# A change to a kernel

A Trainium2 kernel in raw Bass. Each change is traced through the code before it is run; then its result is given, and at the end why.

## The inputs

From the reference program:

~~~python
D_MODEL = 2048
BATCH = 1
SEQ = 256
DEPTH = 2
N_A_LAYERS = DEPTH // 2
N_B_LAYERS = DEPTH - N_A_LAYERS
Q_BLOCK = 128
ROPE_THETA = 10000.0
NORM_EPS = 1e-6
MLA_HEADS = 12
MLA_NOPE_DIM = 128
MLA_ROPE_DIM = 64
MLA_V_DIM = 128
Q_LORA_RANK = 512
KV_LORA_RANK = 512
DIFF_HEADS = 6
DIFF_HEAD_DIM = 128
DIFF_V_DIM = 2 * DIFF_HEAD_DIM
MEM_TOKENS = 256
MEM_HEADS = 4
MEM_HEAD_DIM = 128
D_FF = 5632
CONV_WIDTH = 3
A_IN_WIDTH = Q_LORA_RANK + KV_LORA_RANK + MLA_ROPE_DIM + MEM_HEADS * MEM_HEAD_DIM
B_IN_WIDTH = DIFF_HEADS * 2 * DIFF_HEAD_DIM + MEM_HEADS * MEM_HEAD_DIM
A_OUT_WIDTH = MLA_HEADS * MLA_V_DIM + MEM_HEADS * MEM_HEAD_DIM
B_OUT_WIDTH = DIFF_HEADS * DIFF_V_DIM + MEM_HEADS * MEM_HEAD_DIM
SHARED_KV_WIDTH = DIFF_HEADS * (2 * DIFF_HEAD_DIM + DIFF_V_DIM)
kernel_name = 'hybrid_mla_diffattn_yoco_convffn'
~~~

The reference program's inputs, by name, type and shape:

~~~text
x: float32 [1, 256, 2048]
mem: float32 [1, 256, 2048]
positions: int32 [1, 256]
a_attn_norm_pre: float32 [1, 2048]
a_w_in: float32 [1, 2048, 1600]
a_q_norm: float32 [1, 512]
a_w_uq: float32 [1, 512, 2304]
a_kv_norm: float32 [1, 512]
a_w_ukv: float32 [1, 512, 3072]
a_mem_norm: float32 [1, 2048]
a_w_mem_kv: float32 [1, 2048, 1024]
a_w_o: float32 [1, 2048, 2048]
a_attn_norm_post: float32 [1, 2048]
shared_kv_norm: float32 [2048]
shared_w_kv: float32 [2048, 3072]
b_attn_norm_pre: float32 [1, 2048]
b_w_in: float32 [1, 2048, 2048]
b_lambda_q1: float32 [1, 128]
b_lambda_k1: float32 [1, 128]
b_lambda_q2: float32 [1, 128]
b_lambda_k2: float32 [1, 128]
b_subln: float32 [1, 256]
b_mem_norm: float32 [1, 2048]
b_w_mem_kv: float32 [1, 2048, 1024]
b_w_o: float32 [1, 2048, 2048]
b_attn_norm_post: float32 [1, 2048]
ffn_norm_pre: float32 [2, 2048]
ffn_w_in: float32 [2, 2048, 11264]
ffn_conv_w: float32 [2, 3, 11264]
ffn_conv_b: float32 [2, 11264]
ffn_w_out: float32 [2, 5632, 2048]
ffn_norm_post: float32 [2, 2048]
~~~

## The kernel

This version passes the check below. Parts that the changes do not touch are left out, as marked.

~~~python
import math
from contextlib import ExitStack
import numpy as np
import concourse.bass as bass
from concourse import mybir
P = 128
F32 = mybir.dt.float32
F32R = mybir.dt.float32r
BF16 = mybir.dt.bfloat16
I32 = mybir.dt.int32
ALU = mybir.AluOpType
ACT = mybir.ActivationFunctionType
AX = mybir.AxisListType.X
S = 256
# ... lines 15 to 18 left out
AH, NOPE, RD = 12, 128, 64
# ... lines 20 to 30 left out
R = 4
OUT_PIECES = (((0, 1024), (1024, 1536), (1536, 2048)),
              ((0, 512), (512, 1024), (1024, 1536), (1536, 2048)))
HOLD = R
AHEAD = 3
# ... lines 36 to 64 stand in the diff
            unit(half, p)
            gaps = PAIRS - 1
            for step in between[len(between) * p // gaps:len(between) * (p + 1) // gaps]:
                plain(*step)
        unit_ends.append(len(entries))
        for step in first[-REST:]:
            plain(*step)
        ends.append(len(entries))
        for step in second[-TAILS[half]:]:
            plain(*step)
        ends.append(len(entries))
    return entries, raws, ends, unit_starts, unit_ends
# ... lines 77 to 101 stand in the diff
KVLAT, KVLAT_T = QLAT + DSTEPS, QLAT_T + 1
KVW = LORA + RD
QMEM, QMEM_T = KVLAT + KC, KVLAT_T + 1
UQ, UQ_T = QMEM + DSTEPS, QMEM_T + 1
UKV, UKV_T = UQ + 6 * LSTEPS, UQ_T + 6
OA, OA_T = UKV + 6 * LSTEPS, UKV_T + 6
IN0, IN0_T = OA + 4 * DSTEPS, OA_T + 4
OUT0, OUT0_T = IN0 + 2 * FJ * DSTEPS, IN0_T + 2 * FJ
SKV, SKV_T = OUT0 + OSTEPS, OUT0_T + 4
BQ, BQ_T = SKV + BH * DSTEPS, SKV_T + BH
OB, OB_T = BQ + 4 * DSTEPS, BQ_T + 4
IN1, IN1_T = OB + 4 * DSTEPS, OB_T + 4
OUT1, OUT1_T = IN1 + 2 * FJ * DSTEPS, IN1_T + 2 * FJ
# ... lines 115 to 140 left out
KV_HEADS = 4
CHUNKED = 3
WARM_BANK = 2
TURN_BANK = (7, 6, 4)
# ... lines 145 to 151 left out
PT_BANK_B, OUT_BANK_B = 4, 6
FREE_B = (5, 7)
def groups_before(phase, kind=None):
# ... lines 155 to 157 left out
def score_bank_b(t, j):
    if t == BH - 1:
        return FREE_B[j]
# ... lines 161 to 174 stand in the diff
    if s >= OUT1:
        return OUT1, s - OUT1, UNITS
    return None
def val(const, per, i):
    return const if i is None else i * per + const
def program(nc, x_in, mem_in, positions, inv_freq, w, vec, out):
    with ExitStack() as ctx:
        sem = lambda name: ctx.enter_context(nc.semaphore(name))
        base = 16512
        def at(name, shape, dt, offset):
            return nc.alloc_sbuf_tensor_at(name, shape, dt, offset=base + offset)
        KB = 1024
        X0, XT0, RING0, KVB0, H0, M0 = 0, 16 * KB, 48 * KB, 96 * KB, 104 * KB, 192 * KB
        x = at("x", [P, TT, D], F32, X0)
        xT = at("xT", [P, 2, KC, S], F32R, XT0)
        xT_hi, xT_lo = xT[:, 0], xT[:, 1]
        w_raw = at("w_raw", [P, R, 1024], F32, RING0)
        w_hi = at("w_hi", [P, R, 1024], F32R, RING0 + 16 * KB)
        w_lo = at("w_lo", [P, R, 1024], F32R, RING0 + 32 * KB)
        w_sum = at("w_sum", [P, R, 1024], F32, RING0 + 32 * KB)
# ... lines 195 to 205 stand in the diff
        y_f = at("y_f", [P, TT, D], F32, XT0)
        fold_kept, fold_now = y_f[:, :, 1536:2048], y_f[:, :, 1024:1536]
        gain_f = at("gain_f", [P, D], F32, XT0 + 16 * KB)
        kmT_b = at("kmT_b", [P, MH, M], F32, KVB0)
        vm_b = at("vm_b", [P, 2, MH, P], F32, KVB0 + 4 * KB)
# ... lines 211 to 218 left out
        turns = at("turns", [P, 2, TT, 96], F32, KVB0 + KB)
# ... lines 220 to 287 left out
        def uq_columns(buffer, s, rotary, sorted_):
            a = buffer[:, s % R, 0:768]
            if sorted_:
                a = a[:, KV_HEADS * P:] if rotary else a[:, 0:KV_HEADS * P]
                return a.rearrange("p (h n) -> p h n", h=KV_HEADS)
            a = a.rearrange("p (h n) -> p h n", h=KV_HEADS)
# ... lines 294 to 310 stand in the diff
            raw = w_raw[:, s % R, :].rearrange("p (h k n) -> p k h n", k=2, n=P)[:, kind]
            cols = slice(KV_HEADS * P * kind, KV_HEADS * P * (kind + 1))
            hi, lo = (b[:, s % R, cols].rearrange("p (h n) -> p h n", n=P) for b in (w_hi, w_lo))
            return raw, hi, lo
# ... lines 315 to 318 left out
        def gain_row(s, c):
            return GAIN_ROWS["shared" if s < BQ else "b_pre"] + 2 * ((s - SKV) % DSTEPS) + c
# ... lines 321 to 327 stand in the diff
        mem_landed = [sem(f"mem_landed{k}") for k in range(len(MEM_PIECES))]
        x_landed = [sem(f"x_landed{t}") for t in range(TT)]
# ... lines 330 to 341 left out
        lo_ready = sem("lo_ready")
        step_used = sem("step_used")
# ... lines 344 to 388 left out
        h_hi = sem("h_hi")
        h_lo = sem("h_lo")
# ... lines 391 to 397 stand in the diff
        folded = sem("folded")
# ... lines 399 to 405 stand in the diff
        for m in range(MH):
            ITEMS_A += [("mem", m)] + [("mla", 3 * m + k) for k in range(3)]
# ... lines 408 to 412 left out
        view = {k: v.rearrange("(c p) n -> p c n", p=P) for k, v in w.items()}
# ... lines 414 to 416 left out
        def _(sp):
            def load(s, src, per=0, i=None, width=1024):
                if s >= R:
                    sp.wait_ge(lo_ready, val(s - R + 1, per, i))
                dst = w_raw[:, s % R, 0:width]
                sp.dma_start(dst.rearrange("p (c n) -> p c n", c=src.shape[1]), src)\
                    .then_inc(w_landed[s % R], 16)
            def tile(s0, name, steps, n0, per=0, i=None, width=512, first=0):
                cols = slice(n0, n0 + width) if i is None else bass.ds(n0, width)
# ... lines 426 to 443 left out
            def mem_piece(k):
                a, z = MEM_PIECES[k]
                sp.dma_start(mem[:, :, a:z], mem_in.rearrange("(t p) n -> p t n", p=P)[:, :, a:z])\
                    .then_inc(mem_landed[k], 16)
            def rope_inputs():
                sp.dma_start(lam_rows[:, :, :].rearrange("p k n -> p (k n)"),
                             vec["lambda"].partition_broadcast(P)).then_inc(rope_landed, 16)
                sp.dma_start(freq[:, :], inv_freq.partition_broadcast(P)).then_inc(rope_landed, 16)
                for t in range(TT):
                    sp.dma_start(pos_i[:, t:t + 1],
# ... lines 454 to 469 stand in the diff
            mem_weights(MEMB, "b_w_mem_kv")
            tile(QLAT, "a_w_in", DSTEPS, 0)
            for c in range(KC):
                load(KVLAT + c, view["a_w_in"][:, c:c + 1, LORA:LORA + KVW], width=KVW)
            tile(QMEM, "a_w_in", DSTEPS, 2 * LORA + RD)
            for j in range(AH // KV_HEADS):
                for c in range(KV_STEPS):
                    load(UQ + j * KV_STEPS + c, view["a_w_uq"][:, c:c + 1, 768 * j:768 * (j + 1)],
# ... lines 478 to 500 left out
            for t in range(TT):
                for a, z in OUT_PIECES[t]:
                    stored += 1
                    sp.wait_ge(x_piece, PIECES_OUT + stored)
                    sp.dma_start(out[t * P:(t + 1) * P, a:z], x[:, t, a:z])\
                        .then_inc(out_stored, 16)
            sp.wait_ge(out_stored, 16 * stored)
        @blk.gpsimd
        def _(pool):
# ... lines 510 to 518 left out
            def causal_rows(no):
                nc.gpsimd.memset(mask_row[:, :], 0.0).then_inc(mask_zeroed, 1)
                pool.wait_ge(mask_zeroed, no)
# ... lines 522 to 534 left out
            def gain_rows_of(name, dst, step):
                pool.wait_ge(step_used, step)
                pool.dma_start(dst[:, :], vec[name].partition_broadcast(P)).then_inc(gain_landed, 16)
            def x_leaves(pieces, s_in):
                for q in range(4):
                    pool.wait_ge(x_piece, pieces)
                    pool.wait_ge(step_used, s_in + 1 + 2 * q)
                    pool.dma_start(x_kept[:, :, 512 * q:512 * (q + 1)],
# ... lines 543 to 560 stand in the diff
            pool.wait_ge(step_used, SKV + 2 * DSTEPS)
            pool.dma_start(kmT_b[:, :, :].rearrange("p h m -> p (h m)"), km_kept)\
                .then_inc(kv_back, 16)
            pool.wait_ge(step_used, SKV + 3 * DSTEPS)
            pool.dma_start(vm_b[:, :, :, :].rearrange("p u h n -> p (u h n)"), vm_kept)\
# ... lines 566 to 572 stand in the diff
            def release(tile_no, per=0, i=None):
                if tile_no >= 2:
                    pe.wait_ge(pair_act, val(tile_no - 1, per, i))
                    pe.wait_ge(pair_dve, val(tile_no - 1, per, i))
            def product(s0, steps, tile_no, xhi, xlo, parts, width=512, chunks=2, per=0, i=None,
                        per_t=0, first_chunk=0, late=(), after=None, hold=0, lead=0, turn_done=None,
                        between=None, free_after=None):
# ... lines 580 to 582 left out
                turns = [(k, [part]) for part in parts for k in early]
                turns += [(k, parts) for k in range(lead, steps - hold)]
                turns += [(k, [part]) for part in parts for k in held]
                for k, parts_now in turns:
                    single = k in early or k in held
                    part_no = parts.index(parts_now[0]) if single else None
                    if part_no in (None, 0):
                        pe.wait_ge(lo_ready, val(s0 + k + 1, per, i))
                    for step, part, semaphore, value in late:
                        if k == step and part == part_no:
                            pe.wait_ge(semaphore, value)
                    slot = (s0 + k) % R
                    for c in range(chunks):
# ... lines 596 to 600 left out
                        for mode, bank, o0, on, tok, cols in parts_now:
                            dst = ps[:, bank if bank >= 4 else pair + bank, o0:o0 + on]
                            first = n_ch == 0 and bank not in seen
                            seen.add(bank)
                            last = n_ch == steps * chunks - 1
# ... lines 606 to 636 left out
            def merged_product(s0, tile_no, base, per=0, i=None, per_t=0, late=(), after=None,
                               bank_free=()):
                release(tile_no, per_t, i)
                for k in range(DSTEPS):
                    pe.wait_ge(lo_ready, val(s0 + k + 1, per, i))
                    for step, semaphore, value in late:
                        if k == step:
                            pe.wait_ge(semaphore, value)
                    slot = (s0 + k) % R
# ... lines 646 to 956 left out
            def first_mem_product():
                banks, begun = ((0, 1), (2, 3)), set()
                for k in range(KC):
# ... lines 960 to 962 left out
                    if k < CHUNKED:
# ... lines 964 to 973 left out
                        pe.wait_ge(lo_ready, MEMA + k + 1)
                        mm = value_product(banks[1], wl, xh, begun)
                    else:
                        pe.wait_ge(lo_ready, MEMA + k + 1)
# ... lines 978 to 1056 left out
            def out_product(s0, t0, layer, h_done, turn_done=None):
                begun = set()
                def terms(bank, xh, xl, wh, wl):
                    for q, (st, mv) in enumerate(((xh, wh), (xh, wl), (xl, wh))):
                        mm = nc.tensor.matmul(ps[:, bank, :], st, mv,
                                              start=bank not in begun and q == 0, stop=False,
                                              skip_group_check=True)
                    begun.add(bank)
                    return mm
                def plain(e, k, pair, tokens):
                    wh, wl, _ = out_slot(e)
                    for c in range(2):
                        cols = slice(512 * c, 512 * (c + 1))
                        for t in tokens:
# ... lines 1071 to 1116 stand in the diff
                    held = range(last - (HOLD if half else 0), last)
                    for e in range(OUT_ENDS[2 * half], held.start):
                        pe.wait_ge(lo_ready, s0 + e + 1)
                        plain(e, OUT_ENTRIES[e][2], 0, range(TT)).then_inc(step_used, 1)
                    for t in range(TT):
                        for e in held:
                            if t == 0:
                                pe.wait_ge(lo_ready, s0 + e + 1)
# ... lines 1125 to 1132 left out
            def ffn_in(s_in, t_in, pieces, rstd_no):
# ... lines 1134 to 1152 left out
                def between(k):
# ... lines 1154 to 1178 left out
            def last_ffn_in(s_in, t_in, rstd_no):
# ... lines 1180 to 1184 left out
                def both_halves(k, banks_now, tok=every):
                    slot = (s_in + k) % R
# ... lines 1187 to 1195 left out
                def high_half(k, banks_now):
                    slot = (s_in + k) % R
# ... lines 1198 to 1272 left out
                def terms(k, t, x_part, w_part):
                    slot = (SKV + k) % R
                    for c in range(2):
                        mm = nc.tensor.matmul(ps[:, pair + t, :], x_part[:, 2 * k + c, tok_t[t]],
                                              w_part[:, slot, 512 * c:512 * (c + 1)],
                                              start=t not in started, stop=False,
                                              skip_group_check=True)
                        started.add(t)
                    return mm
# ... lines 1282 to 1409 left out
            last_ffn_in(IN1, IN1_T, 4)
            out_product(OUT1, OUT1_T, 1, h_count[0])
        @blk.scalar
        def _(act):
            n_split = [0]
            count = {"tr": 0, "ss": 0, "held": 0, "part": 0, "bank": 0}
            def out_split(s):
# ... lines 1417 to 1437 stand in the diff
                    out_split(s)
                    return
# ... lines 1440 to 1446 stand in the diff
                    for rotary in (False, True):
                        a = nc.scalar.activation(uq_columns(w_hi, s, rotary, True),
                                                 uq_columns(w_raw, s, rotary, False), ACT.Copy)
                    a.then_inc(hi_ready, 1)
                    return
                if i is None and s < QLAT:
                    row = mem_gain_row(s)
                    for c in kept_kinds(s):
                        raw, hi, _ = kv_columns(s, c)
# ... lines 1456 to 1460 left out
                if i is None and UKV <= s < OA:
                    for c in range(2):
                        raw, hi, _ = kv_columns(s, c)
# ... lines 1464 to 1466 left out
                if i is None and gain_in_split(s):
                    for c in range(2):
                        cols, row = slice(512 * c, 512 * (c + 1)), gain_row(s, c)
# ... lines 1470 to 1515 left out
            def mem_hi(g):
                count["tr"] += 1
                act.wait_ge(tr_ready, count["tr"])
                nc.scalar.activation(mT_hi[:, 2 * g:2 * g + 2, :].rearrange("p c m -> p (c m)"),
                                     ps[:, 4 + g % 4, :], ACT.Copy).then_inc(tr_hi, 1)
# ... lines 1521 to 1798 left out
            def hand_over_to_last_ffn(last_tile, s_in, gain):
                def hi(g, t=None):
# ... lines 1801 to 1803 left out
                    for c in range(2):
                        ch = 2 * g + c
                        src = ps[:, 4 + g % 4, 256 * c:256 * (c + 1)]
# ... lines 1807 to 1836 left out
            def hand_over_to_skv(last_tile):
                def hi(g, t=None):
# ... lines 1839 to 1841 left out
                    src = ps[:, 4 + g % 4, :].rearrange("p (c n) -> p c n", c=2)
# ... lines 1843 to 1866 left out
            def ffn_epilogues(layer, s_in, t_in, g_count):
                splits_to(s_in + CUT)
                def correction(i, j):
                    act.wait_ge(step_used, val(s_in + (j + 1) * DSTEPS, 2 * DSTEPS, i))
                    nc.scalar.activation((u_gate, u_value)[j][:, :, :],
                                         ps[:, 4 * j:4 * j + 4, S:2 * S], ACT.Copy).then_inc(pair_act, 1)
                def first_tap(i, j):
                    act.wait_ge(u_ready, val(2 * g_count + j + 1, 2, i))
# ... lines 1875 to 1881 left out
                def gate(i):
                    act.wait_ge(pair_dve, val(t_in + 1, 2, i))
                    nc.scalar.activation(scratch[:, 0], scratch[:, 0],
                                         ACT.Gelu_apprx_tanh).then_inc(gate_ready, 1)
                def hi_half(i):
                    act.wait_ge(h_ready, val(g_count + 1, 1, i))
# ... lines 1888 to 1900 stand in the diff
                            for k in range(DSTEPS):
                                split(s_in + j * DSTEPS + k + CUT, 2 * DSTEPS, i)
                                ahead = k + CUT + 1 - DSTEPS
# ... lines 1904 to 1976 left out
            nc.scalar.activation(qmT_b[:, 0:2, :].rearrange("p h s -> p (h s)"),
                                 ps[:, 2 * ((BQ_T + 3) % 2), :], ACT.Copy).then_inc(pair_act, 1)
# ... lines 1979 to 2008 left out
        def _(dve):
# ... lines 2010 to 2016 left out
            def out_split(s):
                s0, e, units = out_entry(s)
                kind, _, p, r = OUT_ENTRIES[e]
                hi, lo, sums_now = out_slot(e)
# ... lines 2021 to 2054 stand in the diff
                    return
                if i is not None or s >= CHUNKED:
                    dve.wait_ge(hi_ready, val(s + 1, per, i))
                if i is None and UQ <= s < UKV:
                    for rotary in (False, True):
                        d = nc.vector.tensor_tensor(
                            uq_columns(w_lo, s, rotary, True), uq_columns(w_raw, s, rotary, False),
                            uq_columns(w_hi, s, rotary, True).bitcast(F32), ALU.subtract)
                    d.then_inc(lo_ready, 1)
                    return
                if i is None and s < QLAT:
                    row = mem_gain_row(s)
                    for c in kept_kinds(s):
                        if s < CHUNKED:
                            dve.wait_ge((chunk_hi, hi_ready)[c], s + 1)
                        raw, hi, lo = kv_columns(s, c)
# ... lines 2071 to 2075 left out
                    d.then_inc(lo_ready, 1)
                    return
                if i is None and UKV <= s < OA:
                    for c in range(2):
                        raw, hi, lo = kv_columns(s, c)
                        d = nc.vector.tensor_tensor(lo, raw, hi.bitcast(F32), ALU.subtract)
                    d.then_inc(lo_ready, 1)
                    return
                if i is None and gain_in_split(s):
                    for c in range(2):
                        cols, row = slice(512 * c, 512 * (c + 1)), gain_row(s, c)
# ... lines 2087 to 2090 left out
                    d.then_inc(lo_ready, 1)
                    return
                if i is None and KVLAT <= s < QMEM:
# ... lines 2094 to 2097 left out
                    d.then_inc(lo_ready, 1)
                    return
                nc.vector.tensor_tensor(w_lo[:, s % R, :], w_raw[:, s % R, :],
                                        w_hi[:, s % R, :].bitcast(F32), ALU.subtract)\
                    .then_inc(lo_ready, 1)
# ... lines 2103 to 2572 left out
            def hand_over_to_skv(stage):
                piece, last_tile = stage
                p = SKV_PIECES
                def lo(g, t=None):
# ... lines 2577 to 2579 left out
                    src = ps[:, 4 + g % 4, :].rearrange("p (c n) -> p c n", c=2)
# ... lines 2581 to 2616 left out
            def ffn_epilogues(layer, s_in, t_in, g_count):
                before = linked[0]
                def corrected(i, j, links):
                    dve.wait_ge(pair_act, val(t_in + j + 1, 2, i))
# ... lines 2621 to 2626 left out
                def other_taps(i, j, links):
                    dve.wait_ge(tap_ready, val(2 * g_count + j + 1, 2, i))
# ... lines 2629 to 2639 left out
                def gate_times_value(i, links):
                    dve.wait_ge(pair_dve, val(t_in + 2, 2, i))
                    dve.wait_ge(gate_ready, val(g_count + 1, 1, i))
# ... lines 2643 to 2649 left out
                    nc.vector.tensor_tensor(blocks[:, :, 0, 1, :], blocks[:, :, 0, 1, :],
                                            blocks[:, :, 1, 1, :], ALU.subtract).then_inc(h_ready, 1)
                def lo_half(i):
                    dve.wait_ge(h_hi, val(g_count + 1, 1, i))
                    hs = bass.ds(i * 4, 4)
                    nc.vector.tensor_tensor(hT_lo[:, hs, :], scratch[:, 1], hT_hi[:, hs, :].bitcast(F32),
                                            ALU.subtract).then_inc(h_lo, 1)
                forms = scratch[:, 0].rearrange("p a (b n) -> p a b n", b=2)
                blocks = scratch[:, 1].rearrange("p (b c) (t n) -> p b c t n", c=2, t=TT)
                def even_forms(i, links):
                    dve.wait_ge(h_ready, val(g_count + 1, 1, i))
                    link(nc.vector.tensor_tensor(forms[:, 1], blocks[:, :, 0, 1, :],
                                                 blocks[:, :, 0, 0, :], ALU.subtract), i * links)
                    nc.vector.tensor_tensor(forms[:, 2], forms[:, 1], blocks[:, :, 1, 0, :],
                                            ALU.add).then_inc(s_sums, 1)
# ... lines 2665 to 2675 stand in the diff
                        for j in range(2):
                            for k in range(DSTEPS):
                                split(s_in + j * DSTEPS + k + CUT, 2 * DSTEPS, i)
                                ahead = k + CUT + 1 - DSTEPS
# ... lines 2680 to 2810 left out
    for layer in range(2):
# ... lines 2812 to 2846 left out
~~~

## The check

Each version is built for the chip and then run in the instruction-level simulator with its race detector on. The run must end, and the outputs must be finite and agree with the reference within bounds. A version can fail by a data race, a semaphore race, a deadlock, NaN or inf, wrong values, a read of memory that it has not written, or a refusal by the build. The simulator fills memory that was never written with NaN and refuses most reads of bytes that still belong to an earlier tile.

## Change 1, to the kernel above

~~~diff
--- before.py
+++ after.py
@@ -36,29 +36,32 @@
 CUT = 9
 LATE = 2
 LEAD = R
-PAIRS = 8
+PAIRS = 12
 DSTEPS = KC // 2
 LSTEPS = LORA // P // 2
 FSTEPS = FC // 2
 FJ = F // 512
-LEADS = (CUT, 5)
-REST, TAILS = 3, (4, 8)
+LEADS, REST, TAILS = (CUT, 4), 3, (4, 7)
 def out_order():
     entries, raws = [], []
+    def load(kind, tile, k, e, unit_no=None):
+        raws.append((kind, tile, k, e, unit_no))
+        return len(raws) - 1
     def plain(tile, k):
-        entries.append(("plain", tile, k, len(raws)))
-        raws.append((tile, k, "entry", len(entries) - 1))
+        e = len(entries)
+        entries.append(("plain", tile, k, load("plain", tile, k, e)))
     def unit(half, p):
-        r = len(raws)
-        entries.extend((kind, 2 * half, p, r) for kind in ("left", "corner", "odd", "even"))
-        for tile in (2 * half, 2 * half + 1):
-            raws.append((tile, p, "unit", half * PAIRS + p))
+        e, no = len(entries), half * PAIRS + p
+        for n, kind in enumerate(("left", "corner", "odd")):
+            entries.append((kind, 2 * half, p, load(kind, 2 * half, p, e + n, no)))
+        entries.append(("even", 2 * half, p, None))
     ends, unit_ends, unit_starts = [], [], []
     ks = range(PAIRS, FSTEPS)
     for half in range(2):
         first, second = ([(2 * half + j, k) for k in ks] for j in range(2))
-        between = first[LEADS[half]:-REST] + second[:-TAILS[half]]
-        for step in first[:LEADS[half]]:
+        steps = first[:-REST] + second[:-TAILS[half]]
+        between = steps[LEADS[half]:]
+        for step in steps[:LEADS[half]]:
             plain(*step)
         unit_starts.append(len(entries))
         for p in range(PAIRS):
@@ -77,25 +80,28 @@
 OUT_ENTRIES, OUT_RAWS, OUT_ENDS, UNIT_STARTS, UNIT_ENDS = out_order()
 OSTEPS = len(OUT_ENTRIES)
 EXTRA = OSTEPS - len(OUT_RAWS)
-WIDE = 100
-def out_slots():
-    slots, users, last = [], [], {k: k - R for k in range(R)}
-    last[R] = -1
-    for e in range(OSTEPS):
-        slot = e % R
-        turn = e - UNIT_STARTS[0]
-        if 0 <= turn < WIDE:
-            turn = turn % (R + 1)
-            slot = (UNIT_STARTS[0] + turn - 1) % R if turn else R
+SLOTS = R + 2
+def turns(n, last_wide):
+    wide = (last_wide - CUT) // 12 * 12
+    slots, users, uses, last = [], [], [], {k: k - R for k in range(R)}
+    count = [0] * SLOTS
+    for e in range(n):
+        slot, turn = e % R, e - CUT
+        if 0 <= turn < wide:
+            slot = R + turn % SLOTS if turn % SLOTS < 2 else (CUT + turn % SLOTS - 2) % R
+        count[slot] += 1
         slots.append(slot)
-        users.append(last[slot])
+        users.append(last.get(slot))
+        uses.append(count[slot])
         last[slot] = e
-    assert all(slots[e] == e % R for e in list(range(CUT)) + list(range(OSTEPS - R, OSTEPS)))
-    assert EXTRA % R == 0 and OSTEPS % R == 0
-    return slots, users
-OUT_SLOTS, OUT_USERS = out_slots()
+    assert all(slots[e] == e % R for e in list(range(CUT)) + list(range(n - R, n)))
+    assert n % R == 0
+    return slots, users, uses, CUT + wide, n // R - count[0]
+OUT_SLOTS, OUT_USERS, _, SLOTS_END, _ = turns(OSTEPS, OSTEPS - R)
+RAW_SLOTS, RAW_USERS, RAW_USES, RAWS_END, DIVERTED = turns(len(OUT_RAWS), len(OUT_RAWS) - R)
+X_FREE = max(SLOTS_END, max(raw[3] for raw in OUT_RAWS[:RAWS_END]) + 1)
 UNITS = 2 * PAIRS
-PAIR_ENDS = [e + 1 for e in range(OUT_ENDS[1], OSTEPS) if OUT_ENTRIES[e][0] == "even"]
+UNIT_DONE = [e + 1 for e in range(OSTEPS) if OUT_ENTRIES[e][0] == "even"]
 MEMA, MEMA_T = 0, 0
 MEMB, MEMB_T = MEMA + 2 * DSTEPS, MEMA_T + 2
 QLAT, QLAT_T = MEMB + 2 * DSTEPS, MEMB_T + 2
@@ -161,14 +167,15 @@
     if t >= BH:
         return 2 - 2 * (BQ_T % 2) + t % 2
     return (2 - 2 * (BQ_T % 2) if t < 2 else 2 * (BQ_T % 2)) + j
-def raw_no(s):
-    if s < OUT0:
-        return s
+def raw_use(s):
     if s < SKV:
-        return OUT0 + OUT_ENTRIES[s - OUT0][3]
-    if s < OUT1:
-        return s - EXTRA
-    return OUT1 - EXTRA + OUT_ENTRIES[s - OUT1][3]
+        return s // R + 1
+    return (s - EXTRA) // R + 1 - DIVERTED
+def raw_landed(s0, r):
+    if RAW_SLOTS[r] < R:
+        return raw_use(s0) - 1 + RAW_USES[r]
+    return (s0 == OUT1) * RAW_USES[len(RAW_USES) - 1 - RAW_SLOTS[::-1].index(RAW_SLOTS[r])] \
+        + RAW_USES[r]
 def out_entry(s):
     if OUT0 <= s < SKV:
         return OUT0, s - OUT0, 0
@@ -195,11 +202,16 @@
         w5_hi = at("w5_hi", [P, 1024], F32R, XT0 + 24 * KB)
         w5_lo = at("w5_lo", [P, 1024], F32R, XT0 + 28 * KB)
         w5_sum = at("w5_sum", [P, 1024], F32, XT0 + 28 * KB)
-        raw_blocks = w_raw[:, :, :].rearrange("p r (a n) -> p (r a) n", a=2)
-        s32_hi = at("s32_hi", [P, PAIRS // 2, 512], F32R, X0)
-        s32_lo = at("s32_lo", [P, PAIRS // 2, 512], F32R, X0 + 8 * KB)
-        s4_hi = at("s4_hi", [P, PAIRS // 2, 256], F32R, KVB0)
-        s4_lo = at("s4_lo", [P, PAIRS // 2, 256], F32R, KVB0 + 4 * KB)
+        x_raw = at("x_raw", [P, 2, 1024], F32, X0)
+        w6_hi = at("w6_hi", [P, 1024], F32R, X0 + 8 * KB)
+        w6_lo = at("w6_lo", [P, 1024], F32R, X0 + 12 * KB)
+        w6_sum = at("w6_sum", [P, 1024], F32, X0 + 12 * KB)
+        s_new = at("s_new", [P, 2, 3, 2, P], F32R, KVB0)
+        s_now = at("s_now", [P, 2, 2, 3, P], F32R, KVB0)
+        s_kept = [nc.dram_tensor(f"s_kept{k}", (PAIRS, P, 2, 3, P), F32R, kind="Internal").ap()
+                  for k in range(2)]
+        odd_kept = [nc.dram_tensor(f"odd_kept{k}", (UNITS, P, 2, 512), F32, kind="Internal").ap()
+                    for k in range(2)]
         km_kept = nc.dram_tensor("km_kept", (P, MH * M), F32, kind="Internal").ap()
         vm_kept = nc.dram_tensor("vm_kept", (P, MH * M), F32, kind="Internal").ap()
         x_kept = nc.dram_tensor("x_kept", (P, TT, D), F32, kind="Internal").ap()
@@ -294,17 +306,13 @@
             return a[:, :, P:P + RD] if rotary else a[:, :, 0:P]
         def out_slot(e):
             slot = OUT_SLOTS[e]
-            if slot == R:
-                return w5_hi[:, :], w5_lo[:, :], w5_sum[:, :]
+            if slot >= R:
+                return ((w5_hi[:, :], w5_lo[:, :], w5_sum[:, :]),
+                        (w6_hi[:, :], w6_lo[:, :], w6_sum[:, :]))[slot - R]
             return w_hi[:, slot], w_lo[:, slot], w_sum[:, slot]
-        def unit_blocks(r):
-            left, right = 2 * (r % R), 2 * ((r + 1) % R)
-            outer = slice(left, left + 4, 3) if left < right else slice(right + 1, left + 1, 5)
-            return (raw_blocks[:, outer, :], raw_blocks[:, left + 1], raw_blocks[:, right],
-                    raw_blocks[:, right + 1])
-        def odd_columns(r):
-            low, high = slice(0, 512), slice(512, 1024)
-            return (low, high) if r % R < R - 1 else (high, low)
+        def raw_slot(r):
+            slot = RAW_SLOTS[r]
+            return w_raw[:, slot] if slot < R else x_raw[:, slot - R]
         def mem_gain_row(s):
             return GAIN_ROWS["a_mem" if s < MEMB else "b_mem"] + (s - MEMA) % KC
         def kv_columns(s, kind):
@@ -321,7 +329,7 @@
         def gain_in_split(s):
             return SKV <= s < OB
         ps = ctx.enter_context(nc.psum_tensor("ps", [P, 8, 512], F32))
-        w_landed = [sem(f"w_landed{k}") for k in range(R)]
+        w_landed = [sem(f"w_landed{k}") for k in range(SLOTS)]
         gains_landed = sem("gains_landed")
         conv_landed = sem("conv_landed")
         rope_landed = sem("rope_landed")
@@ -391,7 +399,10 @@
         s_sums = sem("s_sums")
         s_hi = sem("s_hi")
         s_lo = sem("s_lo")
-        odd_sums = sem("odd_sums")
+        odd_copied = sem("odd_copied")
+        odd_summed = sem("odd_summed")
+        s_stored = sem("s_stored")
+        s_landed = sem("s_landed")
         even_sum = sem("even_sum")
         unit_sums = sem("unit_sums")
         fold_copied = sem("fold_copied")
@@ -399,7 +410,6 @@
         x_spilled = sem("x_spilled")
         x_back = sem("x_back")
         kv_summed = sem("kv_summed")
-        kv_spilled = sem("kv_spilled")
         kv_back = sem("kv_back")
         ostd_ready = sem("ostd_ready")
         ITEMS_A = []
@@ -454,16 +464,27 @@
                                  positions[t * P:(t + 1) * P].rearrange("(p a) -> p a", a=1))\
                         .then_inc(rope_landed, 16)
             def out_weights(s_out, name, layer):
-                for r, (j, k, _, _) in enumerate(OUT_RAWS):
-                    if r < R:
-                        sp.wait_ge(lo_ready, s_out + r - R + 1)
-                    elif OUT_RAWS[r - R][2] == "entry":
-                        sp.wait_ge(lo_ready, s_out + OUT_RAWS[r - R][3] + 1)
+                for r, (kind, j, k, _, no) in enumerate(OUT_RAWS):
+                    before = RAW_USERS[r]
+                    if before is None:
+                        sp.wait_ge(x_spilled, 64 * (layer + 1))
+                        if layer == 1:
+                            sp.wait_ge(step_used, s_out)
+                    elif before < 0 or OUT_RAWS[before][0] in ("plain", "odd"):
+                        e = before if before < 0 else OUT_RAWS[before][3]
+                        sp.wait_ge(lo_ready, s_out + e + 1)
                     else:
-                        sp.wait_ge(unit_sums, layer * UNITS + OUT_RAWS[r - R][3] + 1)
-                    sp.dma_start(w_raw[:, r % R, :].rearrange("p (c n) -> p c n", c=2),
-                                 view[name][:, 2 * k:2 * k + 2, 512 * j:512 * (j + 1)])\
-                        .then_inc(w_landed[r % R], 16)
+                        sp.wait_ge(unit_sums, layer * UNITS + OUT_RAWS[before][4] + 1)
+                    dst = raw_slot(r)
+                    if kind == "odd":
+                        sp.wait_ge(odd_summed, 32 * (layer * PAIRS + no // 2 + 1))
+                        src = odd_kept[layer][no].rearrange("p a n -> p (a n)")
+                    elif kind == "corner":
+                        dst, src = dst[:, 0:512], view[name][:, 2 * k + 1, 512 * (j + 1):512 * (j + 2)]
+                    else:
+                        dst = dst.rearrange("p (c n) -> p c n", c=2)
+                        src = view[name][:, 2 * k:2 * k + 2, 512 * j:512 * (j + 1)]
+                    sp.dma_start(dst, src).then_inc(w_landed[RAW_SLOTS[r]], 16)
             sp.dma_start(gain_rows[0:N_GAIN, :], vec["gains"]).then_inc(gains_landed, 16)
             mem_piece(0)
             mem_weights(MEMA, "a_w_mem_kv")
@@ -543,18 +564,58 @@
                                    x[:, :, 512 * q:512 * (q + 1)]).then_inc(x_spilled, 16)
             def x_returns(s_out):
                 for q in range(4):
-                    pool.wait_ge(step_used, s_out + PAIR_ENDS[2 * q + 1])
+                    pool.wait_ge(step_used, s_out + X_FREE + q)
                     pool.dma_start(x[:, :, 512 * q:512 * (q + 1)],
                                    x_kept[:, :, 512 * q:512 * (q + 1)]).then_inc(x_back, 16)
+            def odd_part(layer, n):
+                g, part = n // 4, n % 4
+                half, p = 2 * g // PAIRS, 2 * g % PAIRS
+                chunk, tile, a, op = ((0, 0, 0, None), (1, 1, 1, None), (0, 1, 0, ALU.add),
+                                      (0, 1, 1, ALU.add))[part]
+                src = view[f"ffn_w_out{layer}"][:, 2 * p + chunk:2 * p + chunk + 3:2,
+                                                512 * (2 * half + tile):512 * (2 * half + tile + 1)]
+                dst = odd_kept[layer][2 * g:2 * g + 2, :, a, :].rearrange("u p n -> p u n")
+                if op is None:
+                    pool.dma_start(dst, src).then_inc(odd_copied, 16)
+                else:
+                    pool.wait_ge(odd_copied, 32 * (layer * PAIRS + g + 1))
+                    pool.dma_start(dst, src, accum_op=op).then_inc(odd_summed, 16)
+            def forms_leave(layer, i):
+                pool.wait_ge(s_lo, layer * (PAIRS // 2) + i + 1)
+                for b in range(2):
+                    pool.dma_start(s_kept[layer][2 * i + b], s_new[:, :, :, b, :])\
+                        .then_inc(s_stored, 16)
+            def beside_input(layer, s_in):
+                n = 0
+                for i in range(1, FJ):
+                    for at_step in (1, 4, 7, 10, 13):
+                        pool.wait_ge(step_used, s_in + 16 * i + at_step)
+                        if at_step == 13 and i <= PAIRS // 2:
+                            forms_leave(layer, i - 1)
+                        if n < 4 * PAIRS:
+                            odd_part(layer, n)
+                            n += 1
+                assert n == 4 * PAIRS
+            def forms_return(layer, s_out, no):
+                if no < 2:
+                    pool.wait_ge(s_stored, 32 + 16 * PAIRS * (layer + 1))
+                else:
+                    pool.wait_ge(step_used, s_out + UNIT_DONE[no - 2])
+                pool.dma_start(s_now[:, no % 2], s_kept[layer][no % PAIRS]).then_inc(s_landed, 16)
             x_leaves(PIECES_IN0 + len(FFN_PIECES), IN0)
             pool.wait_ge(kv_summed, 1)
             pool.wait_ge(step_used, IN0 + 9)
             pool.dma_start(km_kept, kmT_b[:, :, :].rearrange("p h m -> p (h m)"))\
-                .then_inc(kv_spilled, 16)
+                .then_inc(s_stored, 16)
             pool.wait_ge(step_used, IN0 + 11)
             pool.dma_start(vm_kept, vm_b[:, :, :, :].rearrange("p u h n -> p (u h n)"))\
-                .then_inc(kv_spilled, 16)
+                .then_inc(s_stored, 16)
+            beside_input(0, IN0)
+            for no in range(2):
+                forms_return(0, OUT0, no)
             gain_rows_of("ffn_post0", gain_f, OUT0)
+            for no in range(2, UNITS):
+                forms_return(0, OUT0, no)
             x_returns(OUT0)
             pool.wait_ge(step_used, SKV)
             causal_rows(2)
@@ -566,7 +627,12 @@
                 .then_inc(kv_back, 16)
             gain_rows_of("b_post", gain_ob, OB)
             x_leaves(PIECES_IN1 + len(LAST_PIECES), IN1)
+            beside_input(1, IN1)
+            for no in range(2):
+                forms_return(1, OUT1, no)
             gain_rows_of("ffn_post1", gain_f, OUT1)
+            for no in range(2, UNITS):
+                forms_return(1, OUT1, no)
             x_returns(OUT1)
         @blk.tensor
         def _(pe):
@@ -1071,46 +1137,45 @@
                             mm = terms(pair + t, hT_hi[:, 2 * k + c, tok_t[t]],
                                        hT_lo[:, 2 * k + c, tok_t[t]], wh[:, cols], wl[:, cols])
                     return mm
-                def unit(e, kind, p, r):
+                def unit(e, kind, p, no):
                     wh, wl, _ = out_slot(e)
                     a, b = slice(0, 512), slice(512, 1024)
                     def h(c, t, cols, bank):
                         return terms(bank, hT_hi[:, 2 * p + c, tok_t[t]],
                                      hT_lo[:, 2 * p + c, tok_t[t]], wh[:, cols], wl[:, cols])
-                    def s(hi, lo, o, cols, bank):
-                        o += P * (p % 2)
-                        return terms(bank, hi[:, p // 2, o:o + P], lo[:, p // 2, o:o + P],
+                    def s(form, cols, bank):
+                        return terms(bank, s_now[:, no % 2, 0, form, :], s_now[:, no % 2, 1, form, :],
                                      wh[:, cols], wl[:, cols])
                     if kind == "left":
                         h(0, 0, a, 4)
                         return h(1, 0, b, 2)
                     if kind == "corner":
-                        return s(s4_hi, s4_lo, 0, a, 0)
+                        pe.wait_ge(s_landed, 16 * (layer * UNITS + no + 1))
+                        return s(2, a, 0)
                     if kind == "odd":
-                        t1, t3 = odd_columns(r)
-                        h(0, 1, t1, 7)
-                        return s(s32_hi, s32_lo, 0, t3, 6)
-                    s(s32_hi, s32_lo, 256, a, 5)
+                        h(0, 1, a, 7)
+                        return s(0, b, 6)
+                    s(1, a, 5)
                     return h(1, 1, b, 3)
                 for half in range(2):
                     release(t0 + 2 * half)
                     begun.clear()
                     first = OUT_ENDS[2 * half - 1] if half else 0
                     for e in range(first, OUT_ENDS[2 * half]):
-                        kind, j, k, r = OUT_ENTRIES[e]
+                        kind, j, k, _ = OUT_ENTRIES[e]
+                        if kind == "left" or j % 2:
+                            release(t0 + 2 * half + 1)
                         if e == UNIT_STARTS[half]:
-                            release(t0 + 2 * half + 1)
                             if half == 0:
                                 pe.wait_ge(pair_act, t0)
                                 pe.wait_ge(pair_dve, t0)
-                                pe.wait_ge(s_lo, (PAIRS // 2) * (layer + 1))
                             else:
                                 pe.wait_ge(folded, 4 * layer + 2)
                         pe.wait_ge(lo_ready, s0 + e + 1)
-                        if half == 0 and (j, k) == (0, FSTEPS - 2):
+                        if half == 0 and kind == "plain" and k == FSTEPS - 2:
                             pe.wait_ge(h_lo, h_done)
                         mm = plain(e, k, 2 - 2 * (j % 2), range(TT)) if kind == "plain" else \
-                            unit(e, kind, k, r)
+                            unit(e, kind, k, half * PAIRS + k)
                         mm.then_inc(step_used, 1)
                     pe.wait_ge(folded, 4 * layer + 2 * half + 1)
                     last = OUT_ENDS[2 * half + 1]
@@ -1417,21 +1482,20 @@
                 s0, e, units = out_entry(s)
                 kind, _, p, r = OUT_ENTRIES[e]
                 hi, _, sums_now = out_slot(e)
-                if kind in ("plain", "left", "corner"):
-                    r += kind == "corner"
-                    no = raw_no(s0) + r
-                    act.wait_ge(w_landed[no % R], 16 * (no // R + 1))
-                elif kind == "odd":
-                    act.wait_ge(odd_sums, units + UNITS // 2 * (e >= OUT_ENDS[1]) + p + 1)
+                if kind == "even":
+                    act.wait_ge(unit_sums, units + UNITS // 2 * (e >= OUT_ENDS[1]) + p + 1)
                 else:
-                    act.wait_ge(unit_sums, units + UNITS // 2 * (e >= OUT_ENDS[1]) + p + 1)
-                act.wait_ge(step_used, s0 + OUT_USERS[e] + 1)
+                    act.wait_ge(w_landed[RAW_SLOTS[r]], 16 * raw_landed(s0, r))
+                if OUT_USERS[e] is None:
+                    act.wait_ge(step_used, s0)
+                    act.wait_ge(x_spilled, 64 * (units // UNITS + 1))
+                else:
+                    act.wait_ge(step_used, s0 + OUT_USERS[e] + 1)
                 if kind == "corner":
-                    a = nc.scalar.activation(hi[:, 0:512], w_raw[:, r % R, 512:1024], ACT.Copy)
-                elif kind in ("plain", "left"):
-                    a = nc.scalar.activation(hi, w_raw[:, r % R, :], ACT.Copy)
+                    a = nc.scalar.activation(hi[:, 0:512], raw_slot(r)[:, 0:512], ACT.Copy)
                 else:
-                    a = nc.scalar.activation(hi, sums_now, ACT.Copy)
+                    src = sums_now if kind == "even" else raw_slot(r)
+                    a = nc.scalar.activation(hi, src, ACT.Copy)
                 a.then_inc(hi_ready, 1)
             def split(s, per=0, i=None):
                 if i is None and out_entry(s):
@@ -1440,7 +1504,7 @@
                 width = 1024
                 if i is None and KVLAT <= s < QMEM:
                     width = KVW
-                act.wait_ge(w_landed[s % R], val(16 * (raw_no(s) // R + 1), 16 * per // R, i))
+                act.wait_ge(w_landed[s % R], val(16 * raw_use(s), 16 * per // R, i))
                 if s >= R:
                     act.wait_ge(step_used, val(s - R + 1, per, i))
                 if i is None and UQ <= s < UKV:
@@ -1888,13 +1952,11 @@
                     nc.scalar.activation(hT_hi[:, bass.ds(i * 4, 4), :], scratch[:, 1],
                                          ACT.Copy).then_inc(h_hi, 1)
                 def sums_hi(i):
-                    act.wait_ge(kv_spilled, 32)
-                    act.wait_ge(x_spilled, 64 * (layer + 1))
+                    act.wait_ge(s_stored, val(32 + layer * 16 * PAIRS, 32, i))
                     act.wait_ge(s_sums, val(layer * (PAIRS // 2) + 1, 1, i))
                     forms = scratch[:, 0].rearrange("p a b -> p (a b)")
-                    at_i = lambda b: b[:, bass.ds(i, 1), :].rearrange("p a n -> p (a n)")
-                    nc.scalar.activation(at_i(s32_hi), forms[:, 0:512], ACT.Copy)
-                    nc.scalar.activation(at_i(s4_hi), forms[:, 512:768], ACT.Copy).then_inc(s_hi, 1)
+                    nc.scalar.activation(s_new[:, 0].rearrange("p f b n -> p (f b n)"), forms[:, 0:768],
+                                         ACT.Copy).then_inc(s_hi, 1)
                 for first, end in ((0, PAIRS // 2), (PAIRS // 2, FJ)):
                     with act.Fori(first, end) as i:
                         for j in range(2):
@@ -2021,34 +2083,26 @@
                 unit_no = units + UNITS // 2 * (e >= OUT_ENDS[1]) + p + 1
                 dve.wait_ge(hi_ready, s + 1)
                 if kind == "corner":
-                    nc.vector.tensor_tensor(lo[:, 0:512], unit_blocks(r)[3],
+                    nc.vector.tensor_tensor(lo[:, 0:512], raw_slot(r)[:, 0:512],
                                             hi[:, 0:512].bitcast(F32), ALU.subtract)\
                         .then_inc(lo_ready, 1)
-                elif kind in ("plain", "left"):
-                    nc.vector.tensor_tensor(lo, w_raw[:, r % R, :], hi.bitcast(F32), ALU.subtract)\
-                        .then_inc(lo_ready, 1)
-                else:
-                    nc.vector.tensor_tensor(lo, sums_now, hi.bitcast(F32), ALU.subtract)\
-                        .then_inc(lo_ready, 1)
-                if kind == "left":
-                    outer, _, b12, _ = unit_blocks(r)
-                    no = raw_no(s0) + r + 1
-                    dve.wait_ge(w_landed[no % R], 16 * (no // R + 1))
-                    dve.wait_ge(step_used, s0 + OUT_USERS[e + 2] + 1)
-                    nc.vector.tensor_tensor(
-                        out_slot(e + 2)[2].rearrange("p (a n) -> p a n", a=2), outer,
-                        b12.unsqueeze(1).to_broadcast([P, 2, 512]), ALU.add)\
-                        .then_inc(odd_sums, 1)
-                if kind == "corner":
-                    _, b21, _, b22 = unit_blocks(r)
-                    odd, even = out_slot(e + 1)[2], out_slot(e + 2)[2]
-                    dve.wait_ge(step_used, s0 + OUT_USERS[e + 2] + 1)
-                    dve.wait_ge(odd_sums, unit_no)
-                    nc.vector.tensor_tensor(even[:, 0:512], odd[:, odd_columns(r)[0]], b22, ALU.add)\
+                    left, right, odd, even = (raw_slot(r - 1), raw_slot(r), raw_slot(r + 1),
+                                              out_slot(e + 2)[2])
+                    dve.wait_ge(w_landed[RAW_SLOTS[r + 1]], 16 * raw_landed(s0, r + 1))
+                    if OUT_USERS[e + 2] is None:
+                        dve.wait_ge(step_used, s0)
+                        dve.wait_ge(x_spilled, 64 * (units // UNITS + 1))
+                    else:
+                        dve.wait_ge(step_used, s0 + OUT_USERS[e + 2] + 1)
+                    nc.vector.tensor_tensor(even[:, 0:512], odd[:, 0:512], right[:, 0:512], ALU.add)\
                         .then_inc(even_sum, 1)
                     dve.wait_ge(even_sum, unit_no)
-                    nc.vector.tensor_tensor(even[:, 512:1024], even[:, 0:512], b21,
+                    nc.vector.tensor_tensor(even[:, 512:1024], even[:, 0:512], left[:, 512:1024],
                                             ALU.add).then_inc(unit_sums, 1)
+                else:
+                    src = sums_now if kind == "even" else raw_slot(r)
+                    nc.vector.tensor_tensor(lo, src, hi.bitcast(F32), ALU.subtract)\
+                        .then_inc(lo_ready, 1)
             def split(s, per=0, i=None):
                 if i is None and out_entry(s):
                     out_split(s)
@@ -2665,11 +2719,9 @@
                 def forms_lo(i):
                     dve.wait_ge(s_hi, val(layer * (PAIRS // 2) + 1, 1, i))
                     flat = scratch[:, 0].rearrange("p a b -> p (a b)")
-                    at_i = lambda b: b[:, bass.ds(i, 1), :].rearrange("p a n -> p (a n)")
-                    nc.vector.tensor_tensor(at_i(s32_lo), flat[:, 0:512], at_i(s32_hi).bitcast(F32),
-                                            ALU.subtract)
-                    nc.vector.tensor_tensor(at_i(s4_lo), flat[:, 512:768], at_i(s4_hi).bitcast(F32),
-                                            ALU.subtract).then_inc(s_lo, 1)
+                    hi, lo = (s_new[:, k].rearrange("p f b n -> p (f b n)") for k in range(2))
+                    nc.vector.tensor_tensor(lo, flat[:, 0:768], hi.bitcast(F32), ALU.subtract)\
+                        .then_inc(s_lo, 1)
                 for first, end, links in ((0, PAIRS // 2, 7), (PAIRS // 2, FJ, 4)):
                     linked[0] = before - links * first
                     with dve.Fori(first, end) as i:
~~~

### Trace

1. Hunks in order.
- `out_order`: PAIRS 8→12, LEADS/REST/TAILS, three raws per unit ("even" has none).
- `turns`: six-slot ring for entries and for raws, `X_FREE`, `UNIT_DONE`.
- `raw_use`, `raw_landed` replace `raw_no`.
- Buffers: `x_raw` and `w6_*` at X0, `s_new`/`s_now` at KVB0, DRAM `s_kept` and `odd_kept`.
- Semaphores: `w_landed` has six members; `odd_copied`, `odd_summed`, `s_stored`, `s_landed` are new; `odd_sums`, `kv_spilled` go.
- SP `out_weights`; Pool `odd_part`, `forms_leave`, `beside_input`, `forms_return`, `x_returns`.
- PE `unit` reads `s_now`; release and `h_lo` conditions change.
- ACT and DVE `out_split`, `sums_hi`, `forms_lo`.

2. Order. `ks` has 10 steps. Half 0: 9 leads + 48 + 4 between + 3 + 4 = 68. Half 1: 4 + 48 + 6 + 3 + 7 = 68. OSTEPS=136, raws 2·(20+36)=112, EXTRA=24. Entry ring: (132-9)//12*12=120, SLOTS_END=129. Entries 9..14 take slots 4,5,1,2,3,0; 123..128 the same; 129 takes slot 1. Raw ring: 96 wide, RAWS_END=105. Both asserts hold.

3. Do the landing counts match? Slots 0..3 each get 20 raws (slot 0: 3+16+1), slots 4 and 5 get 16. DIVERTED=28-20=8. OUT0=296, SKV=432, OUT1=720. `raw_use(432)` = 408//4+1-8 = 95, and 74+20+1=95. `raw_use(720)-1` = 166 = 74+20+72. Slots 4,5 in layer 1 add 16. The counts agree.

4. May SP overwrite a raw too early? Left and corner are released by `unit_sums`, which DVE raises after reading `left[:, 512:1024]` and `right`. The odd raw is released by `lo_ready` of its own entry, behind the even sums on DVE's queue. Raw 105 replaces raw 101, the odd raw of unit 23, so `lo_ready` covers it. At the ring's other end, raw r needs the unit holding r-6 summed; that sum needs at most r-4, already loaded. No cycle appears there.

5. Are the unit sums right? `odd_part` copies b11 into a=0 and b22 into a=1, then adds b12 to both. Slice `2*p+chunk : 2*p+chunk+3 : 2` gives two chunks, for units p and p+1. DVE forms b11+b12+b22, then adds b21 from `left[:, 512:1024]`. These equal the old sums. The accumulating DMAs wait `odd_copied` at 32·(g+1), exactly all that has been issued, so the copies have landed. GpSimd is the issuer that may accumulate.

6. X0. x is 16 KiB; `x_raw` takes the first 8, `w6` the last 8. The first DMA into `x_raw` (raw 9) waits `x_spilled` 64 or 128; ACT waits the same before entries 9 and 10. Return: raws below 105 end at entry 128, so X_FREE=129, and q=3 waits 132. The tail before the held entries covers 129..131, so `step_used` reaches 132 without the held entries. No overlap remains.

7. Forms. `s_new` is 1536·4 = 6 KiB in the 8 KiB at KVB0. Flat 0:768 is form, b, n; forms 2, 0 and 1 go to corner, odd and even, as formerly. `sums_hi(i)` waits 32+32i, plus 192 in layer 1; six `forms_leave` give 192. Can it lock? `forms_leave(i-1)` needs PE step 16i+13, while `s_sums` of i already needs step 16i+16. It cannot. `beside_input` offers 50 places for 48 parts. `forms_return` for units 0 and 1 waits 224 or 416, every store.

8. PE. Entry 6 is tile 0, k=18 (group 9), ahead of the `h_lo` wait at k=20. Is group 9 ready? `lo_ready` s0+7 is raised in the DVE loop trip i=10. The place of `lo_half` in that body is left out; nothing printed shows it later. Entry 7 is tile 1, and `j % 2` releases t0+1 first. Banks 0,1 are thus freed before use.

9. `s_landed`. The Pool issues `forms_return(…, 0)` and `forms_return(…, 1)` back to back: both wait the same `s_stored` value, neither waits for the other, and both `.then_inc(s_landed, 16)`. PE at unit 0's corner runs `pe.wait_ge(s_landed, 16 * (layer * UNITS + no + 1))`, that is 16. Can another increment meet it? Each DMA raises the count by ones from 16 independent engines. The Trainium skill, in its DMA page "DMA: Bandwidth & Descriptors", says two in-flight DMAs sharing a semaphore can let the first's wait pass on the second's early completions, and asks for one semaphore per in-flight slot. An engine may finish its part of both while another has finished neither. Does a later line close it? `s(2, a, 0)` reads `s_now[:, 0]` directly behind the wait. For later units `forms_return(no)` waits only `UNIT_DONE[no-2]`, so no-1 may still be in flight. Nothing closes it.

10. `odd_summed` is also waited on by prefix. Group g's adds have no wait on their own semaphore before group g+1's; the only completion waited on is `odd_copied`. SP waits for 32 at raw 11. By contrast `w_landed` has a member per slot, and `mem_landed` and `x_landed` have one per piece.

11. Remaining: `gain_f` is untouched at XT0+16K, `w5` still waits `step_used` s0, and the new AP shapes match on both sides of each DMA. The splits' placement around the half-0 epilogue is left out.

12. Weighing. Counts, space, values and slot reuse close. What stays open is that `s_landed` is waited on by prefix with two DMAs in flight, met at unit 0's corner of layer 0. The prefix wait on `odd_summed` at raw 11 may be met around the same time. The fault at `s_landed` is a possible rather than a certain order, and a detector that takes one Pool queue's DMAs as completing in order would let it through. The forecast is a semaphore race, with considerable doubt.

Verdict before the run: it fails with a semaphore race (chance of passing: 45 in 100).

### Result

The version failed with a semaphore race.

~~~text
SemaphoreRace: PE (I-5237) waits for semaphore $182 s_landed >= 16, which can be met by Pool (I-1699) (incremented it to 16) and also by Pool (I-1701) (incremented it to 32): on hardware the wait may pass after either.
~~~

## Why change 1 failed

Another version passed the same check. Against the failing version:

~~~diff
--- before.py
+++ after.py
@@ -402,7 +402,7 @@
         odd_copied = sem("odd_copied")
         odd_summed = sem("odd_summed")
         s_stored = sem("s_stored")
-        s_landed = sem("s_landed")
+        s_landed = [sem(f"s_landed{k}") for k in range(2)]
         even_sum = sem("even_sum")
         unit_sums = sem("unit_sums")
         fold_copied = sem("fold_copied")
@@ -579,6 +579,8 @@
                     pool.dma_start(dst, src).then_inc(odd_copied, 16)
                 else:
                     pool.wait_ge(odd_copied, 32 * (layer * PAIRS + g + 1))
+                    if part == 2 and layer + g > 0:
+                        pool.wait_ge(odd_summed, 32 * (layer * PAIRS + g))
                     pool.dma_start(dst, src, accum_op=op).then_inc(odd_summed, 16)
             def forms_leave(layer, i):
                 pool.wait_ge(s_lo, layer * (PAIRS // 2) + i + 1)
@@ -601,7 +603,7 @@
                     pool.wait_ge(s_stored, 32 + 16 * PAIRS * (layer + 1))
                 else:
                     pool.wait_ge(step_used, s_out + UNIT_DONE[no - 2])
-                pool.dma_start(s_now[:, no % 2], s_kept[layer][no % PAIRS]).then_inc(s_landed, 16)
+                pool.dma_start(s_now[:, no % 2], s_kept[layer][no % PAIRS]).then_inc(s_landed[no % 2], 16)
             x_leaves(PIECES_IN0 + len(FFN_PIECES), IN0)
             pool.wait_ge(kv_summed, 1)
             pool.wait_ge(step_used, IN0 + 9)
@@ -1150,7 +1152,7 @@
                         h(0, 0, a, 4)
                         return h(1, 0, b, 2)
                     if kind == "corner":
-                        pe.wait_ge(s_landed, 16 * (layer * UNITS + no + 1))
+                        pe.wait_ge(s_landed[no % 2], 16 * (layer * PAIRS + no // 2 + 1))
                         return s(2, a, 0)
                     if kind == "odd":
                         h(0, 1, a, 7)
~~~

Pool calls `forms_return(0, OUT0, no)` for units 0 and 1 back to back. Both wait `s_stored` for the same value, 32 + 16·12 = 224. Neither waits for the other's data, and each adds 16 to the single `s_landed`. At unit 0's corner PE waits 16·(0·24 + 0 + 1) = 16, then reads `s_now[:, 0]`. Either DMA can supply that 16. These two are likely Pool I-1699 (to 16) and I-1701 (to 32), since the value 16 is waited for only there.

The rule comes from the message. The Trainium skill's page on DMA gives the reason: 16 engines post their increments independently, so two DMAs in flight on one semaphore can meet a wait before the first has landed.

The repair makes `s_landed` a pair indexed by `no % 2`. PE waits 16·(layer·12 + no//2 + 1), because each slot receives 12 loads a layer. Within a layer the next load into a slot waits `UNIT_DONE[no - 2]`, after PE's wait on that slot. Layer 1's first two wait for `s_stored` 416. Each semaphore thus has one load in flight, which is a cure. The added `odd_summed` wait orders each group's accumulating DMAs after the increments of the earlier groups.

By the same page a chip could be harmed: PE could multiply partitions of `s_now` that still hold old bytes. That is not run.

The trace in hindsight. The forecast was right. Step 9 decided it: "both wait the same `s_stored` value, neither waits for the other", with PE's value of 16 matching the message. The recount gives 136 entries, 112 raws, 20 landings on slots 0 to 3 and 16 on slots 4 and 5, and waits of 224 and 416. Step 8's readiness of group 9 and step 11's split placement rested on left-out lines. Step 12's timing of the `odd_summed` wait was a guess. The result settles its doubt about whether the detector takes one Pool queue's DMAs as completing in order: for this pair it does not. Step 10's `odd_summed` wait was not reported in this run; the passing version adds a wait for the earlier groups' 32·(layer·PAIRS + g) before part 2.

To carry over. When a change prefetches through two buffers with DMAs that share one semaphore, check at each partial-count wait whether a later DMA can already be in flight before the counted ones have completed, even from the same queue. If it can, the count does not show which buffer has landed.
